# A change to a kernel

A Trainium2 kernel in raw Bass. Each change is traced through the code before it is run; then its result is given, and at the end why.

## The inputs

From the reference program:

~~~python
D_MODEL = 2048
BATCH = 1
SEQ = 256
DEPTH = 2
D_MIX = D_MODEL
ATTN_WIDTH = D_MIX // 2
ATTN_HEAD_DIM = 128
ATTN_HEADS = ATTN_WIDTH // ATTN_HEAD_DIM
ROPE_DIM = ATTN_HEAD_DIM // 4
ROPE_THETA = 500000.0
MOBA_BLOCK = 256
MOBA_TOPK = 3
Q_CHUNK = 16
SSD_WIDTH = D_MIX - ATTN_WIDTH
SSD_HEAD_DIM = 64
SSD_HEADS = SSD_WIDTH // SSD_HEAD_DIM
SSD_GROUPS = 2
SSD_STATE = 128
SSD_CONV = 4
SSD_CHUNK = 128
CONV_DIM = SSD_WIDTH + 2 * SSD_GROUPS * SSD_STATE
IN_DIM = 3 * ATTN_WIDTH + SSD_WIDTH + CONV_DIM + SSD_HEADS
D_FF = 4 * D_MODEL
NORM_EPS = 1e-6
kernel_name = "hymba_moba_ssd_sandwich_trunk"
_drawn_inputs = setup_inputs
def setup_inputs(seed: int = 0) -> dict:
    key = jax.random.key(seed)
    ks = jax.random.split(key, 18)
    f32 = jnp.float32
    def normal(k, shape, scale):
        return jax.random.normal(k, shape, f32) * scale
    def gain(k, shape):
        return 1.0 + 0.05 * jax.random.normal(k, shape, f32)
    x = jax.random.normal(ks[0], (BATCH, SEQ, D_MODEL), f32)
    offset = jax.random.randint(ks[1], (BATCH, 1), 0, 4096, dtype=jnp.int32)
    positions = offset + jnp.arange(SEQ, dtype=jnp.int32)[None, :]
    dt_init = jnp.exp(jax.random.uniform(ks[9], (DEPTH, SSD_HEADS), f32,
                                         math.log(1e-3), math.log(1e-1)))
    dt_bias = dt_init + jnp.log(-jnp.expm1(-dt_init))
    a_log = jnp.log(jax.random.uniform(ks[10], (DEPTH, SSD_HEADS), f32, 1.0, 16.0))
    return {
        "x": x,
        "positions": positions,
        "pre_mix_norm": gain(ks[2], (DEPTH, D_MODEL)),
        "post_mix_norm": gain(ks[3], (DEPTH, D_MODEL)),
        "pre_mlp_norm": gain(ks[4], (DEPTH, D_MODEL)),
        "post_mlp_norm": gain(ks[5], (DEPTH, D_MODEL)),
        "w_in": normal(ks[6], (DEPTH, D_MODEL, IN_DIM), D_MODEL ** -0.5),
        "conv_w": normal(ks[7], (DEPTH, SSD_CONV, CONV_DIM), SSD_CONV ** -0.5),
        "conv_b": normal(ks[8], (DEPTH, CONV_DIM), 0.01),
        "dt_bias": dt_bias,
        "a_log": a_log,
        "d_skip": gain(ks[11], (DEPTH, SSD_HEADS)),
        "attn_out_norm": gain(ks[12], (DEPTH, ATTN_WIDTH)),
        "ssd_out_norm": gain(ks[13], (DEPTH, SSD_WIDTH)),
        "w_out": normal(ks[14], (DEPTH, D_MIX, D_MODEL), D_MIX ** -0.5),
        "w_up": normal(ks[15], (DEPTH, D_MODEL, D_FF), D_MODEL ** -0.5),
        "w_down": normal(ks[16], (DEPTH, D_FF, D_MODEL), D_FF ** -0.5),
    }
def setup_inputs(seed=0):
    import zlib
    import numpy as np
    out = dict(_drawn_inputs(seed))
    spreads = {}
    factors = {'conv_b': 6.096}
    for name, (base, spread) in spreads.items():
        noise = np.random.default_rng([zlib.crc32(name.encode()), seed]).standard_normal(out[name].shape)
        drawn = base * np.exp(spread * noise) if base else spread * noise
        out[name] = __import__('jax').numpy.asarray(drawn.astype(out[name].dtype))
    for name, factor in factors.items():
        out[name] = (out[name] * factor).astype(out[name].dtype)
    return out
~~~

## The kernel

This version passes the check below. Parts that the changes do not touch are left out, as marked.

~~~python
# ... lines 1 to 4 stand in the diff
ALU = mybir.AluOpType
ACT = mybir.ActivationFunctionType
AX = mybir.AxisListType
F32 = mybir.dt.float32
F32R = mybir.dt.float32r
I32 = mybir.dt.int32
BF16 = mybir.dt.bfloat16
P = 128
DEPTH, D, SEQ, DFF = 2, 2048, 256, 8192
TT = SEQ // P
KT = D // P
HEADS, DH, ROPE, THETA = 8, 128, 32, 500000.0
HALF = ROPE // 2
AW = HEADS * DH
SH, SP_, SG, SN, TAPS = 16, 64, 2, 128, 4
SW = SH * SP_
# ... lines 21 to 23 left out
RING = 4
CK = 2
CB = 512
NC = KT // CK
W = CK * CB
WARM = 12
AHEAD = 3
B_XBC, B_Q, B_K, B_V, B_Z, B_OUT, B_MLP = 0, 3, 5, 7, 9, 11, 15
QUARTERS = 4
QB = DFF // QUARTERS // CB
NB = B_MLP + QUARTERS * 2 * QB
MIX_SLOTS = B_MLP * NC
COL_Q, COL_K, COL_V, COL_Z, COL_XBC = 0, AW, 2 * AW, 3 * AW, 3 * AW + SW
COL_DT = COL_XBC + CONV
NCT = CONV // P
G_MIX, G_MLP, G_ATTN, G_SSD = 0, KT, 2 * KT, 2 * KT + AW // P
G_TAP = G_SSD + SW // P
G_BIAS = G_TAP + TAPS * NCT
# ... lines 42 to 69 left out
NORM_BEFORE = {AHEAD: (0, 1), AHEAD + 1: (2, 3)}
NORM_BEHIND = {AHEAD + 2: (4,), AHEAD + 3: (5,), AHEAD + 4: (6,), AHEAD + 5: (7,)}
def is_first(q, i):
    return type(q) is int and type(i) is int and q == 0 and i == 0
def leaves(b):
    return NC * (b + 1) + AHEAD - 1
def trunk(nc, x, positions, pre_mix_norm, post_mix_norm, pre_mlp_norm, post_mlp_norm, w_in, conv_w,
          conv_b, dt_bias, a_log, d_skip, attn_out_norm, ssd_out_norm, w_out, w_up, w_down, out):
    ctx = ExitStack()
    with ctx:
        def sb(name, shape, dt=F32):
            return ctx.enter_context(nc.sbuf_tensor(name, shape, dt))
        raw = sb("raw", [P, RING, W])
        w_hi = sb("w_hi", [P, RING, W], F32R)
        w_lo = sb("w_lo", [P, RING, W], F32R)
        x_sb = sb("x_sb", [P, TT, D])
        a_both = sb("a_both", [P, KT, 2, SEQ], F32R)
        u_hi = sb("u_hi", [P, KT, SEQ], F32R)
        u_lo = sb("u_lo", [P, KT, SEQ], F32R)
        ybuf = sb("ybuf", [P, TT * D])
        xbcT = sb("xbcT", [P, NCT, SEQ])
# ... lines 91 to 94 left out
        convr = sb("convr", [P, 2, 2, TAPS - 1 + SEQ])
        wk = sb("wk", [P, 4, CB])
        cbm = sb("cbm", [P, TT * SG, P])
        wdt_both = sb("wdt_both", [P, 2 * KT * SH + P - 2 * SH], F32R)
# ... lines 99 to 104 left out
        cosT = sb("cosT", [ROPE, SEQ])
        sinT = sb("sinT", [ROPE, SEQ])
        inv_row = sb("inv_row", [P, SEQ])
# ... lines 108 to 124 left out
        wide = [ctx.enter_context(nc.psum_tensor(f"wide{i}", [P, 4, CB], F32)) for i in range(2)]
        acc = [[wide[0][:, 2 * i + j] for j in range(2)] for i in range(2)]
        M = [wide[1][:, i] for i in range(4)]
        down_acc = [acc[1], [M[2], M[3]]]
        a_hi, a_lo = a_both[:, :, 0], a_both[:, :, 1]
        qk = ybuf[:, :].rearrange("p (h s) -> p h s", s=SEQ)
# ... lines 131 to 134 left out
        rope_t = convr[0:ROPE, 0, :, TAPS - 1:]
        wdt = wk[:, 3, 0:KT * SH].rearrange("p (k n) -> p k n", n=SH)
        dtT = wk[:, 0, 0:SEQ]
        wdt_parts = wdt_both[:, 0:2 * KT * SH].rearrange("p (k a n) -> p k a n", a=2, n=SH)
# ... lines 139 to 141 left out
        tab_pos, tab_angle, tab_turn, tab_sin = (tab[:, i * SEQ:(i + 1) * SEQ] for i in range(1, 5))
# ... lines 143 to 149 left out
        diag = wk[:, 1, 0:SEQ].rearrange("p (t n) -> p t n", t=TT)
        junk = cbm[:, :, :].rearrange("p a n -> p (a n)")
        up_banks = 2 * QB * QUARTERS
        per = dict(
            hi_ready=NB * NC,
            split_done=NB * NC,
            mm_done=NB * NC,
            x_ready=16,
            xT_mm=16, xT_hi=16, xT_ready=16,
            x_ms=1, x_inv=1,
# ... lines 160 to 165 stand in the diff
            sega_hi=8, sega_ready=8, seg_mm=8, sege_ready=8, segm_ready=8, yd_mm=8, yoff_mm=2,
            y_added=4, yoff_mul=2, yoff_added=2,
            rope_swapped=8, rope_mul=8, rope_cos=8, rope_ready=8,
            score_mm=4, nmax_ready=4, probs_ready=4, pt_mm=4, pt_a=4, pt_v=4, pv_mm=4, attn_out=4,
            attn_ms=1, attn_inv=1, attn_ready=1, attnT_mm=4, attnT_hi=4, attnT_ready=4,
# ... lines 171 to 181 left out
        sem = {n: ctx.enter_context(nc.semaphore(n)) for n in per}
        raw_landed = [ctx.enter_context(nc.semaphore(f"raw_landed{s}")) for s in range(RING)]
        acc_free = [ctx.enter_context(nc.semaphore(f"acc_free{i}")) for i in range(2)]
        names = ["const_step", "const_ready", "ident_ready", "prm_landed", "out_norms_landed", "row_landed", "row_ready", "pos_landed",
                 "table_step", "table_angle", "table_sin", "table_ready", "prm_mm", "prm_copied",
                 "out_landed"]
        x_landed = [ctx.enter_context(nc.semaphore(f"x_landed{c}")) for c in range(4)]
        once = {n: ctx.enter_context(nc.semaphore(n)) for n in names}
        def upto(name, l, n):
# ... lines 191 to 204 stand in the diff
            n = SH // SG
            return a[:, g * n:(g + 1) * n].unsqueeze(2).broadcast_to([P, n, SP_])
        def four(a):
            return a.rearrange("p (h n) -> p h n", h=4)
        block = ctx.enter_context(nc.Block())
# ... lines 210 to 214 left out
            engine.dma_start(probs[r0:r0 + n, 0:DEPTH * P].rearrange("r (l n) -> r l n", n=P),
                             a.rearrange("l (r n) -> r l n", n=P)).then_inc(once[landed], 16)
        @block.sync
        def _(sp):
            def load(b, c, src):
# ... lines 220 to 234 stand in the diff
                    with sp.Fori(0, QB) as i:
                        load_block(l * NB + q * (2 * QB) + i + B_MLP, w_up, l, 0, q * (QB * CB) + i * CB)
                    with sp.Fori(0, QB) as i:
                        load_block(l * NB + q * (2 * QB) + i + (B_MLP + QB), w_down, l, q * (QB * CB), i * CB)
            for c in range(AHEAD):
                load(DEPTH * NB, c, w_in[0, c * CK * P:(c + 1) * CK * P, COL_XBC:COL_XBC + CB])
            for c in range(4):
                for t in range(TT):
                    sp.wait_ge(*upto("x_ready", DEPTH, 2 * c + t + 1))
                    sp.dma_start(out[0, t * P:(t + 1) * P, c * CB:(c + 1) * CB],
                                 x_sb[:, t, c * CB:(c + 1) * CB]).then_inc(once["out_landed"], 16)
            for s in range(RING):
                sp.wait_ge(raw_landed[s], 16 * (2 * DEPTH * NB + (1 if s < AHEAD else 0)))
            sp.wait_ge(once["out_landed"], 16 * 4 * TT)
        @block.gpsimd
        def _(pool):
            step, ready = once["const_step"], once["const_ready"]
            pool.memset(ident[:], 0.0).then_inc(step, 1)
            pool.memset(sq[:], 0.0).then_inc(sem["mm_done"], RING)
            pool.memset(ysq[:], 0.0).then_inc(acc_free[0], 2)
            pool.memset(minus_half[:], -0.5).then_inc(acc_free[1], 2)
# ... lines 256 to 272 left out
            pool.memset(convr[:, :, :, 0:TAPS - 1], 0.0).then_inc(ready, 1)
# ... lines 274 to 292 left out
            pool.tensor_copy(wdt_both[:, 2 * KT * SH:], wdt_w).then_inc(ready, 1)
# ... lines 294 to 296 left out
            pool.tensor_scalar(cosT[:], tab_turn, -2.0, 1.0, ALU.mult, ALU.add).then_inc(once["table_ready"], 1)
# ... lines 298 to 301 left out
            with pool.Fori(0, DEPTH) as l:
# ... lines 303 to 305 left out
                pool.wait_ge(sem["mm_done"], RING + chunk(l * NB, 0))
                pool.dma_start(wdt, w_in[bass.ds(l, 1), :, COL_DT:COL_DT + SH]
# ... lines 308 to 339 left out
                pool.wait_ge(*upto("xT_ready", l, 16))
                pool.tensor_copy(row[:].rearrange("p i n -> p (i n)"),
                                 row_all[:].rearrange("p l i n -> p (l i n)")[:, bass.ds(l * (3 * SH) + 3 * SH, 3 * SH)])
                pool.tensor_copy(prm[:], prm_next[:].rearrange("p l n -> p (l n)")[:, bass.ds(l * NPRM, NPRM)])\
# ... lines 344 to 346 left out
        def _(act):
            act.dma_start(tab_pos.bitcast(I32), positions[0].partition_broadcast(ROPE))\
                .then_inc(once["pos_landed"], 16)
            load_parameters(act, "prm_landed", G_MIX, KT, pre_mix_norm)
            load_parameters(act, "prm_landed", G_MLP, KT, pre_mlp_norm)
            load_x(act, 0)
            act.wait_ge(sem["split_done"], RING)
            act.activation(tab_first, mx[0:ROPE, :], ACT.Sin).then_inc(once["table_sin"], 1)
            def round_hi(b, c):
                act.wait_ge(raw_landed[c % RING], (b * (NC // RING) + c // RING + 1) * 16)
                act.wait_ge(sem["mm_done"], chunk(b, c) + 1)
                act.activation(w_hi[:, c % RING], raw[:, c % RING], ACT.Copy).then_inc(sem["hi_ready"], 1)
            round_hi(0, 0)
            act.wait_ge(once["prm_mm"], DEPTH)
            act.activation(prm[:], M[2][:, 0:NPRM], ACT.Copy).then_inc(sem["prm_ready"], 1)
# ... lines 362 to 367 left out
            with act.Fori(0, DEPTH) as l:
# ... lines 369 to 374 left out
                def load_gain(gains):
                    act.dma_start(zg[:], gains[bass.ds(l, 1)].rearrange("a n -> (a n)").partition_broadcast(P))\
                        .then_inc(sem["gain_landed"], 16)
                def x_hi(n, j, gain):
                    act.wait_ge(*upto("xT_mm", l, 8 * n + j + 1))
                    for kk in range(2):
                        k = 2 * j + kk
                        ins = act.activation(a_hi[:, k], M[j % 4][:, kk * SEQ:(kk + 1) * SEQ], ACT.Copy,
# ... lines 383 to 388 left out
                def norm_turn(n, slot, gain, split):
# ... lines 390 to 394 left out
                    if AHEAD <= slot < AHEAD + 4:
                        x_squares(n, slot - AHEAD)
                def to_hi(name, n, j, bank, gain):
                    act.wait_ge(*upto(name + "_mm", l, n))
                    for kk in range(2):
                        k = 2 * j + kk
                        ins = act.activation(u_hi[:, k], M[bank][:, kk * SEQ:(kk + 1) * SEQ], ACT.Copy,
                                             scale=prm[:, gain + k:gain + k + 1])
                    ins.then_inc(sem[name + "_hi"], 1)
                act.wait_ge(*upto("prm_ready", l, 1))
# ... lines 405 to 410 stand in the diff
                    if slot == leaves(0):
                        act.wait_ge(*upto("diag_mm", l, 1))
                        act.activation(inv_row[:], M[0][:, 0:SEQ], ACT.Copy).then_inc(sem["inv_row_ready"], 1)
                    if slot == AD_DT:
                        act.wait_ge(*upto("dt_abs", l, 1))
# ... lines 416 to 422 left out
                    for i in range(3):
                        if slot == leaves(i) + 3:
                            act.wait_ge(*upto("conv_step", l, 16 * (i + 1)))
                            act.activation(xbcT[:, 4 * i:4 * i + 4], xbcT[:, 4 * i:4 * i + 4], ACT.Silu)\
                                .then_inc(sem["silu_ready"], 1)
                    for i in range(TT * SG):
                        if slot == AD_XTOK + i:
                            t, g = divmod(i, SG)
                            act.wait_ge(*upto("xtok_mm", l, i + 1))
                            act.activation(x_tok[:, t, g * CB:(g + 1) * CB], M[i][:], ACT.Copy)\
                                .then_inc(sem["xtok_ready"], 1)
                    if slot == AD_CB:
                        act.wait_ge(*upto("btok_mm", l, 1))
                        act.activation(b_tok[:].rearrange("p g n -> p (g n)"), M[0][:, 0:SG * SN], ACT.Copy)\
                            .then_inc(sem["btok_ready"], 1)
                    if slot == AD_STATE:
                        act.wait_ge(*upto("state_mm", l, 1))
                        act.activation(wk[:, 2], M[0][:], ACT.Copy)
                        act.activation(wk[:, 3], M[3][:], ACT.Copy).then_inc(sem["state_ready"], 1)
# ... lines 442 to 447 left out
                    for p in range(4):
# ... lines 449 to 459 left out
                        if slot == AD_PT[p]:
                            act.wait_ge(*upto("pt_mm", l, p + 1))
                            act.activation(probsT[:, 0:3 * P], M[1][:, 0:3 * P], ACT.Copy).then_inc(sem["pt_a"], 1)
                    for i in range(2):
                        if slot == leaves(B_V + i):
                            act.wait_ge(*through(l, B_V + i))
                            for t in range(TT):
                                act.activation(v_tok[:, t, i * CB:(i + 1) * CB], acc[(B_V + i) % 2][t][:], ACT.Copy,
                                               scale=st[:, X_INV, t:t + 1]).then_inc(acc_free[(B_V + i) % 2], 1)
                    for g in range(SG):
                        if slot == leaves(B_Z + g):
                            act.wait_ge(*through(l, B_Z + g))
                            for t in range(TT):
                                act.activation(zs[:, t, g * CB:(g + 1) * CB], acc[(B_Z + g) % 2][t][:], ACT.Silu,
                                               scale=st[:, X_INV, t:t + 1]).then_inc(acc_free[(B_Z + g) % 2], 1)
                        if slot == leaves(B_Z + g) + 1:
# ... lines 476 to 492 left out
                    for i in range(4):
                        if slot == leaves(B_OUT + i):
                            for t in range(TT):
                                first = (i, t) == (3, 0)
                                act.wait_ge(*(upto("tile_done", l, 1) if first else through(l, B_OUT + i)))
                                a = acc[(B_OUT + i) % 2][t]
                                square(a[:], ysq[:, t, i:i + 1])
                def up_pair(q, i):
                    for j in range(2):
# ... lines 502 to 509 left out
                        if first:
                            assert squares[0] == SQ_X1
                            act.wait_ge(*left(l, B_MLP - 1, 2))
                            load_gain(post_mlp_norm)
                        act.wait_ge(sem["mm_done"], RING + chunk(b + 1, 0))
# ... lines 515 to 518 left out
                        for k in range(2):
                            n = q * (2 * QB) + i * 4 + (2 * j + k)
                            act.wait_ge(*upto("u_sq", l, n + 3))
                            u = u_hi[:, 8 * i + 4 * j + 2 * k:8 * i + 4 * j + 2 * k + 2] if type(i) is int else \
                                u_hi[:, bass.ds(i * 8 + (4 * j + 2 * k), 2)]
                            act.activation(u.rearrange("p k s -> p (k s)"), wk[:, 2 + k], ACT.Copy)\
                                .then_inc(sem["u_hi_ready"], 1)
                def down_pair(q, i):
                    for j in range(2):
                        b = l * NB + q * (2 * QB) + i * 2 + (B_MLP + QB + j)
                        for c in range(AHEAD, NC):
                            round_hi(b, c)
                        for c in range(AHEAD):
# ... lines 532 to 540 left out
                with act.Fori(0, QUARTERS - 1) as q:
                    with act.Fori(0, QB // 2) as i:
                        down_pair(q, i)
                    with act.Fori(0, QB // 2) as i:
# ... lines 545 to 549 left out
        def _(pe):
# ... lines 551 to 556 left out
            def take(b, c):
                pe.wait_ge(sem["split_done"], RING + 1 + chunk(b, c))
            def token_chunk(c, banks, s_hi, s_lo, tile_first=False):
                for i in range(CK * TT):
                    kk, t = (i % CK, i // CK) if tile_first else (i // TT, i % TT)
                    k = c * CK + kk
                    wh, wl = (w[:, c % RING, kk * CB:(kk + 1) * CB] for w in (w_hi, w_lo))
                    o = banks[t]
# ... lines 565 to 567 left out
                    ins = pe.matmul(o, sl, wh, start=False, stop=(k == KT - 1))
                    if tile_first and i == CK - 1:
                        ins.then_inc(sem["tile_done"], 1)
                ins.then_inc(sem["mm_done"], 1)
            def feature_chunk(c, par, lo_ready=None):
                def o(m):
                    return acc[par][m // 2][:, m % 2 * SEQ:(m % 2 + 1) * SEQ]
                def w(a, kk, m):
                    return a[:, c % RING, kk * CB + m * P:kk * CB + (m + 1) * P]
                if lo_ready:
                    for kk in range(CK):
                        k = c * CK + kk
                        for m in range(CB // P):
                            pe.matmul(o(m), w(w_hi, kk, m), a_hi[:, k], start=(k == 0 and m % 2 == 0), stop=False,
                                      skip_group_check=True)
                            pe.matmul(o(m), w(w_lo, kk, m), a_hi[:, k], start=False, stop=False,
                                      skip_group_check=True)
                    pe.wait_ge(*lo_ready)
                    for kk in range(CK):
                        for m in range(CB // P):
                            ins = pe.matmul(o(m), w(w_hi, kk, m), a_lo[:, c * CK + kk], start=False, stop=False,
                                            skip_group_check=True)
                    ins.then_inc(sem["mm_done"], 1)
                    return
                for kk in range(CK):
                    k = c * CK + kk
                    for m in range(CB // P):
                        pe.matmul(o(m), w(w_hi, kk, m), a_hi[:, k], start=(k == 0 and m % 2 == 0), stop=False,
                                  skip_group_check=True)
# ... lines 597 to 602 stand in the diff
                    return a[:, c % RING, kk * CB + m * P:kk * CB + (m + 1) * P]
                if lo_ready:
                    take(b, c)
                    for kk in range(CK):
                        k = c * CK + kk
                        for m in range(CB // P):
                            pe.matmul(wide[j][:, m, 0:SEQ], w(w_hi, kk, m), a_hi[:, k], start=(k == 0), stop=False,
                                      skip_group_check=True)
                            pe.matmul(wide[j][:, m, 0:SEQ], w(w_lo, kk, m), a_hi[:, k], start=False, stop=False,
                                      skip_group_check=True)
                    pe.wait_ge(*lo_ready)
                    for kk in range(CK):
                        for m in range(CB // P):
                            ins = pe.matmul(wide[j][:, m, SEQ:2 * SEQ], w(w_hi, kk, m), a_lo[:, c * CK + kk],
                                            start=False, stop=False, skip_group_check=True)
                    ins.then_inc(sem["mm_done"], 1)
                    return
                pe.wait_ge(sem["hi_ready"], chunk(b, c) + 1)
                for kk in range(CK):
                    k = c * CK + kk
                    for m in range(CB // P):
                        pe.matmul(wide[j][:, m], w(w_hi, kk, m), a_both[:, k].rearrange("p a s -> p (a s)"),
                                  start=(k == 0), stop=False, skip_group_check=True)
                take(b, c)
                for kk in range(CK):
                    k = c * CK + kk
                    for m in range(CB // P):
                        ins = pe.matmul(wide[j][:, m, 0:SEQ], w(w_lo, kk, m), a_hi[:, k], start=False,
                                        stop=(k == KT - 1), skip_group_check=True)
                ins.then_inc(sem["mm_done"], 1)
            with pe.Fori(0, DEPTH) as l:
                def x_turn(n, j):
                    if j % 2 == 0:
                        pe.wait_ge(*upto("x_ready", l, 8 * n + j + 2))
                    if j >= 4:
                        pe.wait_ge(*upto("xT_ready", l, 8 * n + j - 3))
                    for kk in range(2):
                        for t in range(TT):
                            k = 2 * j + kk
                            ins = pe.transpose(M[j % 4][:, kk * SEQ + t * P:kk * SEQ + (t + 1) * P],
                                               x_sb[:, t, k * P:(k + 1) * P], ident[:])
                    ins.then_inc(sem["xT_mm"], 1)
                def inv_row_and_dt():
# ... lines 646 to 651 left out
                    o = M[1][:, 0:SEQ]
                    for k in range(KT):
                        w = wdt_both[:, k * 2 * SH:k * 2 * SH + P]
                        pe.matmul(o, w, a_hi[:, k], start=(k == 0), stop=False)
                        ins = pe.matmul(o, w, a_lo[:, k], start=False, stop=(k == KT - 1))
# ... lines 657 to 662 left out
                def decays():
                    pe.wait_ge(*upto("adt_ready", l, 1))
                    pe.wait_ge(*upto("inv_row_ready", l, 1))
# ... lines 666 to 668 left out
                def x_tokens(i):
                    t, g = divmod(i, SG)
# ... lines 671 to 721 left out
                def scores(p):
# ... lines 723 to 727 left out
                    for hh in range(2):
                        h = 2 * p + hh
                        o = M[0][:, hh * SEQ:(hh + 1) * SEQ]
                        pe.matmul(o, qk[:, h, P:SEQ], qk[:, HEADS + h], start=(hh == 0), stop=False,
                                  skip_group_check=True)
                        pe.matmul(o[:, P:SEQ], ident_b[:], cmask[:], start=False, stop=True,
                                  skip_group_check=True)
                    for hh in range(2):
                        h = 2 * p + hh
                        o = M[3][:, hh * P:(hh + 1) * P]
                        pe.matmul(o, qk[:, h, 0:P], qk[:, HEADS + h, 0:P], start=(hh == 0), stop=False,
                                  skip_group_check=True)
                        ins = pe.matmul(o, ident_b[:], cmask[:], start=False, stop=True, skip_group_check=True)
# ... lines 741 to 752 left out
                def values(p):
                    pe.wait_ge(*upto("pt_a", l, p + 1))
                    pe.wait_ge(*upto("pt_v", l, p + 1))
                    pe.wait_ge(*left(l, B_V + p // 2, 2))
# ... lines 757 to 766 left out
                def attn_turn(j):
# ... lines 768 to 771 left out
                    for kk in range(2):
                        for t in range(TT):
                            ins = pe.transpose(M[ATTNT_BANK[j]][:, kk * SEQ + t * P:kk * SEQ + (t + 1) * P],
                                               attn[:, 2 * j + kk, t, :], ident[:])
                    ins.then_inc(sem["attnT_mm"], 1)
                def ssd_turn(j):
# ... lines 778 to 782 left out
                    for kk in range(2):
                        for t in range(TT):
                            k = 2 * j + kk
                            ins = pe.transpose(M[SSDT_BANK[j]][:, kk * SEQ + t * P:kk * SEQ + (t + 1) * P],
                                               ys[:, t, k * P:(k + 1) * P], ident[:])
                    ins.then_inc(sem["ssdT_mm"], 1)
                def stay_warm():
                    for _ in range(WARM):
                        pe.matmul(M[0][:, 0:P], ident[:], ident[:], start=True, stop=True)
                stay_warm()
                x_turn(0, 0)
# ... lines 794 to 811 stand in the diff
                        token_chunk(c, acc[b % 2], u_hi, u_lo, slot == MIX_SLOTS - 1)
                    for j in NORM_PE.get(slot, ()):
                        x_turn(0, j)
                    if slot == PE_DT:
                        inv_row_and_dt()
# ... lines 817 to 842 left out
                def up_pair(q, i):
                    for j in range(2):
# ... lines 845 to 849 left out
                        if first:
                            pe.wait_ge(*left(l, B_OUT + 2, 2))
                            pe.wait_ge(*left(l, B_OUT + 3, 2))
                        pe.wait_ge(*up_left(l, j, q * (QB // 2) + i, 0))
                        pe.wait_ge(*down_left(l, j, q * (QB // 2), 0))
                        for c in range(NC):
                            b = l * NB + q * (2 * QB) + i * 2 + (B_MLP + j)
                            hi_first = first and c == 0
                            pe.wait_ge(*upto("xT_hi" if hi_first else "xT_ready", l, 8 + c + 1))
                            wide_chunk(c, j, b, upto("xT_ready", l, 8 + 1) if hi_first else None)
# ... lines 860 to 862 left out
                def down_pair(q, i):
                    for j in range(2):
                        pe.wait_ge(*up_left(l, j, (q + 1) * (QB // 2), 0))
                        pe.wait_ge(*down_left(l, j, q * (QB // 2) + i, 0))
                        for c in range(NC):
                            take(l * NB + q * (2 * QB) + i * 2 + (B_MLP + QB + j), c)
                            pe.wait_ge(*upto("u_ready", l, q * (2 * QB) + (c + 1)))
                            last = type(q) is int and (i, j, c) == (QB // 2 - 1, 1, NC - 1)
# ... lines 871 to 873 left out
                with pe.Fori(0, QUARTERS - 1) as q:
                    with pe.Fori(0, QB // 2) as i:
                        down_pair(q, i)
                    with pe.Fori(0, QB // 2) as i:
# ... lines 878 to 881 left out
        def _(dve):
            dve.memset(mx[:], 0.0).then_inc(sem["split_done"], RING)
# ... lines 884 to 889 left out
            def split_lo(b, c):
                dve.wait_ge(sem["hi_ready"], chunk(b, c) + 1)
                dve.tensor_tensor(w_lo[:, c % RING], raw[:, c % RING], w_hi[:, c % RING].bitcast(F32),
                                  ALU.subtract).then_inc(sem["split_done"], 1)
# ... lines 894 to 919 left out
            with dve.Fori(0, DEPTH) as l:
# ... lines 921 to 925 left out
                def x_lo(n, j, gain):
                    dve.wait_ge(*upto("xT_hi", l, 8 * n + j + 1))
                    for kk in range(2):
                        k = 2 * j + kk
                        ins = dve.scalar_tensor_tensor(a_lo[:, k], M[j % 4][:, kk * SEQ:(kk + 1) * SEQ],
                                                       prm[:, gain + k:gain + k + 1], a_hi[:, k].bitcast(F32),
                                                       ALU.mult, ALU.subtract)
                    ins.then_inc(sem["xT_ready"], 1)
                def x_mean(squares):
                    dve.wait_ge(*upto("squared", l, squares))
                    link(dve.tensor_reduce(st[:, X_SUM], sq[:], AX.X, ALU.add))
                    dve.tensor_scalar(st[:, X_MS], st[:, X_SUM], 1.0 / D, EPS, ALU.mult, ALU.add)\
                        .then_inc(sem["x_ms"], 1)
                def to_lo(name, n, j, bank, gain):
                    dve.wait_ge(*upto(name + "_hi", l, n))
                    for kk in range(2):
                        k = 2 * j + kk
                        ins = dve.scalar_tensor_tensor(u_lo[:, k], M[bank][:, kk * SEQ:(kk + 1) * SEQ],
# ... lines 944 to 946 left out
                def y_mean(squares):
                    dve.wait_ge(*upto("squared", l, squares))
                    link(dve.tensor_reduce(st[:, Y_SUM], ysq[:], AX.X, ALU.add))
                    if squares == SQ_Y0:
                        ins = dve.tensor_scalar(st[:, Y_MS], st[:, Y_SUM], 1.0 / D, EPS, ALU.mult, ALU.add)
                    else:
                        ins = dve.scalar_tensor_tensor(st[:, Y_MS], st[:, Y_SUM], 1.0 / D, st[:, X_EPS],
                                                       ALU.mult, ALU.add)
                    ins.then_inc(sem["y_ms"], 1)
                def update_x(n, c):
# ... lines 957 to 959 left out
                    for t in range(TT):
                        dve.wait_ge(*(upto("y_gained", l, 2 * c + t + 1) if n else left(l, B_OUT + c, t + 1)))
                        dve.scalar_tensor_tensor(x_sb[:, t, cols], y[:, t, cols], st[:, Y_INV, t:t + 1],
                                                 x_sb[:, t, cols], ALU.mult, ALU.add).then_inc(sem["x_ready"], 1)
                def norm_turn(n, slot, gain, split):
                    for j in NORM_BEFORE.get(slot, ()):
                        if n and slot == AHEAD:
# ... lines 967 to 969 left out
                    if n and slot in (AHEAD, AHEAD + 1):
                        update_x(0, slot - AHEAD + 2)
                    for j in NORM_BEHIND.get(slot, ()):
                        x_lo(n, j, gain)
                def dt_steps():
                    dve.wait_ge(*upto("dt_turned", l, 1))
                    dve.wait_ge(*upto("x_inv", l, 1))
                    for t in range(TT):
                        for part in range(2):
                            src = M[1][:, t * P + part * SH:t * P + (part + 1) * SH]
                            link(dve.scalar_tensor_tensor(dts[:, DT_IN, t], src, st[:, X_INV, t:t + 1],
                                                          dts[:, DT_IN, t] if part else row[:, 0],
                                                          ALU.mult, ALU.add))
# ... lines 983 to 985 left out
                    link(dve.tensor_scalar(dts[:, DT_TMP], dts[:, DT_EXP], 2.0, None, ALU.add))
# ... lines 987 to 990 left out
                    for k in (15, 13, 11, 9, 7, 5, 3):
                        link(dve.scalar_tensor_tensor(dts[:, DT], dts[:, DT], 1.0 / k, dts[:, DT_S2],
                                                      ALU.add, ALU.mult))
                    link(dve.scalar_tensor_tensor(dts[:, DT], dts[:, DT], 1.0, dts[:, DT_S], ALU.add, ALU.mult))
                    link(dve.tensor_scalar(dts[:, DT_TMP], dts[:, DT_IN], 0.0, None, ALU.max))
                    link(dve.scalar_tensor_tensor(dts[:, DT], dts[:, DT], 2.0, dts[:, DT_TMP], ALU.mult, ALU.add))
                    dve.wait_ge(*upto("row_exp", l, 1))
                    link(dve.scalar_tensor_tensor(dts[:, A_DT], dts[:, DT], -1.0,
                                                  row[:, 1].unsqueeze(1).broadcast_to([P, TT, SH]),
                                                  ALU.mult, ALU.mult))
                    dve.tensor_copy(adt_hi[:], dts[:, A_DT]).then_inc(sem["adt_hi_ready"], 1)
                    dve.wait_ge(*upto("adt_hi_ready", l, 1))
                    dve.tensor_tensor(adt_lo[:], dts[:, A_DT], adt_hi[:].bitcast(F32), ALU.subtract)\
# ... lines 1004 to 1010 stand in the diff
                            n = n0 + 2 * (TAPS - 1 - tap) + m
                            src = convr[:, k, m, tap:tap + SEQ]
                            wt = prm[:, G_TAP + tap * NCT + ct:G_TAP + tap * NCT + ct + 1]
                            if tap == TAPS - 1:
                                ins = dve.tensor_scalar(xbcT[:, ct], src, wt, prm[:, G_BIAS + ct:G_BIAS + ct + 1],
                                                        ALU.mult, ALU.add)
                            else:
                                dve.wait_ge(*upto("conv_step", l, n - 1))
                                ins = dve.scalar_tensor_tensor(xbcT[:, ct], src, wt, xbcT[:, ct],
                                                               ALU.mult, ALU.add)
                            ins.then_inc(sem["conv_step"], 1)
                def two(a):
                    return a.rearrange("p (m s) -> p m s", m=2)
                inv_two = inv_row[:].unsqueeze(1).broadcast_to([P, 2, SEQ])
                dve.wait_ge(*upto("prm_ready", l, 1))
                for slot in range(AHEAD, MIX_SLOTS + AHEAD):
# ... lines 1027 to 1033 stand in the diff
                    if slot == AHEAD + 4:
                        x_mean(SQ_X0)
                    if slot == AD_DIAG:
                        dve.wait_ge(*upto("x_inv", l, 1))
                        for t in range(TT):
                            ins = dve.tensor_scalar(diag[:, t], ident[:], st[:, X_INV, t:t + 1], None, ALU.mult)
                        ins.then_inc(sem["diag_ready"], 1)
# ... lines 1041 to 1057 stand in the diff
                    if slot == AD_DT:
                        dt_steps()
                    if slot == AD_XDT:
                        for i in range(TT * SG):
                            t, g = divmod(i, SG)
# ... lines 1063 to 1082 left out
                    for j in range(4):
                        if slot == AD_Y[j]:
                            t, g = divmod(j, SG)
                            dve.wait_ge(*upto("yd_mm", l, 2 * j + 2))
                            ysg = ys[:, t, g * CB:(g + 1) * CB]
                            dve.tensor_tensor(ysg, ysg, M[3 * g][:], ALU.add).then_inc(sem["y_added"], 1)
                            if t:
# ... lines 1090 to 1095 left out
                                dve.tensor_tensor(ysg, ysg, wk[:, 2 + g], ALU.add).then_inc(sem["yoff_added"], 1)
                    for r in range(8):
                        if slot == AD_ROPE[r]:
                            dve.stream_shuffle(rope_t, qk[0:ROPE, 2 * r:2 * r + 2],
# ... lines 1100 to 1102 left out
                            dve.tensor_tensor(rope_t, rope_t,
                                              sinT[:].unsqueeze(1).broadcast_to([ROPE, 2, SEQ]), ALU.mult)\
                                .then_inc(sem["rope_mul"], 1)
                        if slot == AD_ROPE[r] + 1:
                            dve.wait_ge(*upto("rope_mul", l, r + 1))
                            dve.wait_ge(*upto("rope_cos", l, r + 1))
                            rot = qk[0:ROPE, 2 * r:2 * r + 2]
                            dve.tensor_tensor(rot, rot, rope_t, ALU.add).then_inc(sem["rope_ready"], 1)
                    for p in range(4):
                        if slot == AD_SOFT[p]:
                            dve.wait_ge(*upto("score_mm", l, p + 1))
                            mxv = mx[:].rearrange("p (h t) -> p h t", t=TT)
                            link(dve.tensor_reduce(mxv[:, :, 1], two(M[0][:]), AX.X, ALU.max))
                            link(dve.tensor_reduce(mxv[:, :, 0], two(M[3][:, 0:2 * P]), AX.X, ALU.max))
# ... lines 1117 to 1127 left out
                    if slot == AD_ATTN_NORM:
                        dve.wait_ge(*upto("squared", l, SQ_A))
                        dve.tensor_scalar(st[:, A_MS], ssq[:, 0], 1.0 / AW, EPS, ALU.mult, ALU.add)\
# ... lines 1131 to 1137 left out
                    for g in range(SG):
                        ms, inv = (S0_MS, S0_INV) if g == 0 else (S1_MS, S1_INV)
                        if slot == leaves(B_Z + g):
                            dve.wait_ge(*left(l, B_Z + g, 2))
# ... lines 1142 to 1156 left out
                    for i in range(4):
                        if slot == leaves(B_OUT + i):
                            if i == 0:
                                dve.wait_ge(*upto("gain_landed", l, 16))
                            for t in range(TT):
# ... lines 1162 to 1165 left out
                                dve.tensor_tensor(y[:, t, cols], acc[(B_OUT + i) % 2][t][:], zg[:, cols], ALU.mult)\
                                    .then_inc(acc_free[(B_OUT + i) % 2], 1)
# ... lines 1168 to 1212 left out
                def down_pair(q, i):
                    for j in range(2):
# ... lines 1215 to 1223 left out
                        for t in range(TT):
# ... lines 1225 to 1228 left out
                            else:
                                dve.wait_ge(sem["mm_done"], RING + chunk(b + 1, 0))
                            dve.tensor_tensor(yp, yp, down_acc[j][t], ALU.add).then_inc(sem[f"down_left{j}"], 1)
# ... lines 1232 to 1268 left out
~~~

## The check

Each version is built for the chip and then run in the instruction-level simulator with its race detector on. The run must end, and the outputs must be finite and agree with the reference within bounds. A version can fail by a data race, a semaphore race, a deadlock, NaN or inf, wrong values, a read of memory that it has not written, or a refusal by the build. The simulator fills memory that was never written with NaN and refuses most reads of bytes that still belong to an earlier tile.

## Change 1, to the kernel above

~~~diff
--- before.py
+++ after.py
@@ -1,4 +1,5 @@
 from contextlib import ExitStack
+import itertools
 import numpy as np
 import concourse.bass as bass
 from concourse import mybir
@@ -160,6 +161,7 @@
             diag_ready=1, diag_mm=1, inv_row_ready=1,
             prm_ready=1, wdt_landed=16, wdt_hi_ready=1, wdt_ready=1,
             dt_mm=1, dtT_ready=1, dt_turned=1, dt_abs=1, dt_exp=1, row_exp=1, adt_hi_ready=1, adt_ready=1, decay_mm=1, decay_ready=1,
+            right_half=12, half_scaled=12,
             conv_step=48, silu_ready=3,
             xtok_mm=4, xtok_ready=4, skip_done=4, xdt_ready=4, xdd_ready=2,
             btok_mm=1, btok_ready=1, cb_mm=1, cbm_ready=1, state_mm=1, state_ready=1,
@@ -191,14 +193,29 @@
             return sem[name], l * per[name] + n
         def chunk(b, c):
             return b * NC + c
+        def half_through(l, b, k):
+            return sem["mm_done"], RING + chunk(l * NB + b, 0) + NC // 2 * (k + 1)
+        def half_left(l, b, k):
+            return acc_free[1 - k], l * per_acc[1 - k] + 2 + 2 * b + (2 if k else 0)
+        def half(b, k):
+            return 2 * (b - 1) + k + 1
+        def half_slot(b, k):
+            return NC * b + NC // 2 * (k + 1) + AHEAD - 1
         def through(l, b):
             return sem["mm_done"], RING + chunk(l * NB + b + 1, 0)
+        per_acc = [2 * (1 + (B_V - 1) + (B_MLP - B_V) // 2), 2 * ((B_V - 1) + (B_MLP - B_V) // 2)]
         def left(l, b, n):
-            return acc_free[b % 2], 2 * (l * ((B_MLP + 1 - b % 2) // 2) + b // 2) + 2 + n
+            before = 0 if b == 0 else 2 * (B_V - 1 + (b - B_V) // 2) + (0 if b % 2 else 2)
+            return acc_free[b % 2], l * per_acc[b % 2] + before + 2 + n
         def up_left(l, j, pairs, n):
             return sem[f"up_left{j}"], l * per["up_left0"] + 2 * pairs + 2 + n
         def down_left(l, j, pairs, n):
             return sem[f"down_left{j}"], l * per["down_left0"] + 2 * pairs + 2 + n
+        def half_home(b, k):
+            r = (b - B_Q) * 2 + k
+            return convr[:, k, :, TAPS - 1:] if b < B_Q else qk[:, 2 * r:2 * r + 2]
+        def pair(i):
+            return wide[0][:, 2 * i:2 * i + 2]
         def heads8(a, t, g):
             return a[:, t, g * CB:(g + 1) * CB].rearrange("p (h n) -> p h n", h=SH // SG)
         def per_head(a, g):
@@ -220,15 +237,26 @@
                 sp.wait_ge(sem["split_done"], chunk(b, c) + 1)
                 sp.dma_start(raw[:, c % RING].rearrange("p (k n) -> p k n", k=CK),
                              src.rearrange("(k p) n -> p k n", p=P)).then_inc(raw_landed[c % RING], 16)
+            def load_halves(b, w, l, c0):
+                for c in range(NC):
+                    k, c4 = divmod(c, NC // 2)
+                    sp.wait_ge(sem["split_done"], chunk(b, c) + 1)
+                    sp.dma_start(raw[:, c % RING].rearrange("p (k n) -> p k n", k=2 * CK),
+                                 w[l, c4 * 2 * CK * P:(c4 + 1) * 2 * CK * P, bass.ds(c0 + k * SEQ, SEQ)]
+                                 .rearrange("(k p) n -> p k n", p=P)).then_inc(raw_landed[c % RING], 16)
             def load_block(b, w, l, r0, c0):
                 for c in range(NC):
                     load(b, c, w[l, bass.ds(r0 + c * CK * P, CK * P), bass.ds(c0, CB)])
             load_parameters(sp, "prm_landed", G_TAP, TAPS * NCT, conv_w.rearrange("l k n -> l (k n)"))
             load_parameters(sp, "prm_landed", G_BIAS, NCT, conv_b)
             with sp.Fori(0, DEPTH) as l:
-                for b0, n, c0 in ((B_XBC, B_Q - B_XBC, COL_XBC), (B_Q, B_OUT - B_Q, COL_Q)):
-                    with sp.Fori(0, n) as i:
-                        load_block(l * NB + b0 + i, w_in, l, 0, i * CB + c0)
+                load_block(l * NB + B_XBC, w_in, l, 0, COL_XBC)
+                with sp.Fori(0, B_Q - B_XBC - 1) as i:
+                    load_halves(l * NB + (B_XBC + 1) + i, w_in, l, i * CB + (COL_XBC + CB))
+                with sp.Fori(0, B_V - B_Q) as i:
+                    load_halves(l * NB + B_Q + i, w_in, l, i * CB + COL_Q)
+                with sp.Fori(0, B_OUT - B_V) as i:
+                    load_block(l * NB + B_V + i, w_in, l, 0, i * CB + COL_V)
                 with sp.Fori(0, B_MLP - B_OUT) as i:
                     load_block(l * NB + B_OUT + i, w_out, l, 0, i * CB)
                 with sp.Fori(0, QUARTERS) as q:
@@ -405,6 +433,13 @@
                 for slot in range(AHEAD, MIX_SLOTS + AHEAD):
                     b, c = divmod(slot, NC)
                     norm_turn(0, slot, G_MIX, lambda: round_hi(l * NB + b, c))
+                    for i, k in itertools.product(range(1, B_V), range(2)):
+                        if slot == half_slot(i, k):
+                            act.wait_ge(*half_through(l, i, k))
+                            if i in (B_XBC + 1, B_XBC + 2):
+                                act.wait_ge(*upto("conv_step", l, 16 * (i - 1) + 8 * (k + 1)))
+                            act.activation(half_home(i, k), pair(1 - k)[:, :, SEQ:2 * SEQ], ACT.Copy)\
+                                .then_inc(sem["right_half"], 1)
                     if slot == AD_DIAG:
                         act.wait_ge(*upto("wdt_landed", l, 16))
                         act.activation(wdt_hi, wdt, ACT.Copy).then_inc(sem["wdt_hi_ready"], 1)
@@ -597,6 +632,24 @@
                         pe.matmul(o(m), w(w_hi, kk, m), a_lo[:, k], start=False, stop=False, skip_group_check=True)
                         ins = pe.matmul(o(m), w(w_lo, kk, m), a_hi[:, k], start=False, stop=(k == KT - 1),
                                         skip_group_check=True)
+                ins.then_inc(sem["mm_done"], 1)
+            def half_chunk(c, b):
+                k, c4 = divmod(c, NC // 2)
+                banks = acc[1 - k]
+                def w(a, kk, m):
+                    return a[:, c % RING, kk * SEQ + m * P:kk * SEQ + (m + 1) * P]
+                pe.wait_ge(sem["hi_ready"], chunk(b, c) + 1)
+                for kk in range(2 * CK):
+                    kt = c4 * 2 * CK + kk
+                    for m in range(2):
+                        pe.matmul(banks[m], w(w_hi, kk, m), a_both[:, kt].rearrange("p a s -> p (a s)"),
+                                  start=(kt == 0), stop=False, skip_group_check=True)
+                take(b, c)
+                for kk in range(2 * CK):
+                    kt = c4 * 2 * CK + kk
+                    for m in range(2):
+                        ins = pe.matmul(banks[m][:, 0:SEQ], w(w_lo, kk, m), a_hi[:, kt], start=False,
+                                        stop=(kt == KT - 1), skip_group_check=True)
                 ins.then_inc(sem["mm_done"], 1)
             def wide_chunk(c, j, b, lo_ready=None):
                 def w(a, kk, m):
@@ -794,18 +847,26 @@
                 x_turn(0, 1)
                 for slot in range(MIX_SLOTS):
                     b, c = divmod(slot, NC)
-                    if c == 0:
+                    if 0 < b < B_V:
+                        if c == 0:
+                            pe.wait_ge(*(half_left(l, b - 1, 0) if b > 1 else (acc_free[1], l * per_acc[1] + 2)))
+                        if c == NC // 2:
+                            pe.wait_ge(*(half_left(l, b - 1, 1) if b > 1 else left(l, 0, 2)))
+                    elif c == 0:
                         pe.wait_ge(*left(l, b, 0))
                     if slot == 0:
                         pe.wait_ge(*down_left(l, 0, 0, 0))
                         pe.wait_ge(*down_left(l, 1, 0, 0))
-                    take(l * NB + b, c)
+                    if b == 0 or b >= B_V:
+                        take(l * NB + b, c)
                     if b == 0:
                         pe.wait_ge(*upto("xT_ready" if c else "xT_hi", l, c + 1))
                     if b == B_OUT:
                         pe.wait_ge(*(upto("attnT_ready", l, c + 1) if c < 4 else upto("ssdT_ready", l, c - 3)))
-                    if b < B_V:
-                        feature_chunk(c, b % 2, upto("xT_ready", l, 1) if slot == 0 else None)
+                    if b == 0:
+                        feature_chunk(c, 0, upto("xT_ready", l, 1) if slot == 0 else None)
+                    elif b < B_V:
+                        half_chunk(c, l * NB + b)
                     elif b < B_OUT:
                         token_chunk(c, acc[b % 2], a_hi, a_lo)
                     else:
@@ -1004,7 +1065,7 @@
                         .then_inc(sem["adt_ready"], 1)
                 def conv(b, k):
                     n0 = 16 * b + 8 * k
-                    dve.wait_ge(*left(l, b, k + 1))
+                    dve.wait_ge(*(upto("half_scaled", l, half(b, k)) if b else left(l, 0, k + 1)))
                     for tap in range(TAPS - 1, -1, -1):
                         for m in range(2):
                             ct = 4 * b + 2 * k + m
@@ -1027,7 +1088,7 @@
                     b, c = divmod(slot, NC)
                     if slot in AD_ROPE:
                         r = AD_ROPE.index(slot)
-                        dve.wait_ge(*left(l, B_Q + r // 2, r % 2 + 1))
+                        dve.wait_ge(*upto("half_scaled", l, half(B_Q + r // 2, r % 2)))
                         if r:
                             dve.wait_ge(*upto("rope_ready", l, r))
                     norm_turn(0, slot, G_MIX, lambda: split_lo(l * NB + b, c))
@@ -1041,17 +1102,22 @@
                         dve.wait_ge(*upto("wdt_hi_ready", l, 1))
                         dve.tensor_tensor(wdt_lo, wdt, wdt_hi.bitcast(F32), ALU.subtract)\
                             .then_inc(sem["wdt_ready"], 1)
-                    for i in range(B_V):
-                        if slot == leaves(i):
-                            dve.wait_ge(*through(l, i))
-                            dve.wait_ge(*upto("inv_row_ready", l, 1))
-                            for k in range(2):
-                                r = (i - B_Q) * 2 + k
-                                dst = convr[:, k, :, TAPS - 1:] if i < B_Q else qk[:, 2 * r:2 * r + 2]
-                                dve.tensor_tensor(dst, two(acc[i % 2][k][:]), inv_two, ALU.mult)\
-                                    .then_inc(acc_free[i % 2], 1)
-                        if i < B_Q and slot in (leaves(i) + 1, leaves(i) + 2):
-                            conv(i, slot - leaves(i) - 1)
+                    if slot == leaves(0):
+                        dve.wait_ge(*through(l, 0))
+                        dve.wait_ge(*upto("inv_row_ready", l, 1))
+                        for k in range(2):
+                            dve.tensor_tensor(convr[:, k, :, TAPS - 1:], two(acc[0][k][:]), inv_two, ALU.mult)\
+                                .then_inc(acc_free[0], 1)
+                    for i, k in itertools.product(range(1, B_V), range(2)):
+                        if slot == half_slot(i, k):
+                            dst = half_home(i, k)
+                            dve.wait_ge(*upto("right_half", l, half(i, k)))
+                            dve.tensor_tensor(dst, pair(1 - k)[:, :, 0:SEQ], dst, ALU.add).then_inc(acc_free[1 - k], 2)
+                            dve.wait_ge(*half_left(l, i, k))
+                            dve.tensor_tensor(dst, dst, inv_two, ALU.mult).then_inc(sem["half_scaled"], 1)
+                    for i, k in itertools.product(range(B_Q), range(2)):
+                        if slot == leaves(i) + 1 + k:
+                            conv(i, k)
                     if slot == AD_DTT:
                         dve.wait_ge(*upto("dt_mm", l, 1))
                         dve.tensor_copy(dtT, M[1][:, 0:SEQ]).then_inc(sem["dtT_ready"], 1)
~~~

### Trace

1. The hunks, in the diff's order.
 - Import of `itertools`.
 - `per`: new semaphores `right_half=12`, `half_scaled=12`.
 - Helpers: `half_through`, `half_left`, `half`, `half_slot`, `per_acc`, a rewritten `left`, `half_home`, `pair`.
 - SP: `load_halves` for blocks 1..6, `load_block` for block 0 and for V, Z.
 - ACT: copies columns SEQ..2·SEQ of a bank pair into `convr`/`qk`, incrementing `right_half`.
 - PE: `half_chunk` into `acc[1 - k]`; new bank waits; `take` moved inside.
 - DVE: `conv` and rope wait on `half_scaled`; block 0 evacuated alone; blocks 1..6 by add, then scale.

2. Weight layout. Here NC = 8, CK = 2, W = 1024. For c = 0, k = 0 and c4 = 0: rows 0..511, columns c0..c0+255, placed as `(k n)` with four row tiles of 256. c = 3 takes rows 1536..2047; c = 4 has k = 1, rows 0..511, columns c0+256. PE reads `kk * SEQ + m * P`, with `kt = c4 * 2 * CK + kk` running 0..15 in each half. The two sides agree. The source columns: block 1 starts at COL_XBC+CB, block 3 at COL_Q, block 7 at COL_V = 2·AW, which equals the former COL_Q + 4·512. Trips 2, 4 and 4 cover blocks 1–2, 3–6, 7–10.

3. Is the sum complete? The matmul with moving `a_both` puts w_hi·a_hi in columns 0..255 and w_hi·a_lo in 256..511; w_lo·a_hi is added to 0..255. Left plus right is the old three-term product. `start=(kt == 0)` comes once per bank and covers its 512 columns; by the Trainium skill's PSUM page the clear covers that whole 2 KiB bank, so nothing of the other bank's group is lost. Output size is 512 fp32, one bank exactly. Feature order: the old `o(m)` used m = 2k + m', the new one column k·256 + m'·128, so `convr[:, k, m']` and head 2r + m' are unchanged.

4. Weight ring. `half_chunk` waits `hi_ready` ≥ chunk+1, where `round_hi` adds one per chunk in order from 0; the w_lo matmuls follow `take`. `mm_done` rises by one at the last w_lo matmul, and TensorE matmuls complete in program order per the Trainium skill. `round_hi` for chunk n then waits for chunk n−4. SP's `split_done` wait has the same value as in `load`. All raw, hi and lo reuse is covered.

5. Does `acc_free` count correctly? Per layer, `acc_free[0]` gets 2 from block 0, 12 from the six k = 1 halves, 8 from blocks 8, 10, 12, 14: 22 = 2·(1+6+4). `acc_free[1]` gets 12 + 8 = 20. With the initial 2: `half_left(0,1,0)` = 4 on `acc_free[1]`; `half_left(0,1,1)` = 6 on `acc_free[0]`, after 2+2+2; `half_left(0,6,1)` = 16. `left(0,7,0)` = 14, `left(0,8,0)` = 16, `left(0,9,0)` = 16, `left(0,14,2)` = 24 = 2+22. Layer 1 starts from 22 and 24. These are exact.
 `left` for b = 1..6 would now be wrong, for instance `left(0,3,1)` gives 11. No printed call uses those blocks: `conv` uses b = 0 only, rope uses `half_scaled`. The omitted lines cannot be examined for another caller.

6. Bank reuse. PE block 1, c = 0 writes `acc[1]`; block 0 used `acc[0]` only. The wait `l * per_acc[1] + 2` covers the previous layer's projections, and slot 0 waits for both `down_left`. c = 4 writes `acc[0]` after `left(l, 0, 2)`. Block 2 c = 0 waits for `half_left(l,1,0)`, c = 4 for `half_left(l,1,1)`; block 7 c = 0 needs 14, block 8 needs 16. Can ACT and DVE meet in a bank? DVE waits `right_half`, incremented when the ACT copy completes, and PE waits on the DVE add. The three are serial on each pair, while PE works in the other pair.

7. DVE read-after-write: the add carries `.then_inc(acc_free[1 - k], 2)`, then `dve.wait_ge(*half_left(l, i, k))` stands before the multiply on `dst`. That value includes this very add, and no other increment can supply it because later writers of the pair wait for it. The Trainium skill warns that DVE order alone does not make such a read safe; the wait does.

8. WAR on `convr`. ACT for block 1, k = 0 waits `conv_step` 8, k = 1 waits 16; block 2 waits 24 and 32. `conv(b,k)` ends at 16b+8k+8, so the matching half has been fully read. `conv(1,0)` runs at slot 19, after the scales at 14 and 18. The pad columns 0..2 are not written by ACT.
 For rope, the wait stands before the half code of its slot. The former wait had to be met by DVE's own increment at `leaves`, also later in the slot body, so `AD_ROPE[r]` lies beyond `leaves(B_Q + r // 2)`, and the new increment falls no later.

9. ACT is a new writer of `ybuf` through `qk`, at slots 30..58. In layer 1 the old content is `y`. DVE reads `y` in `update_x` and increments `x_ready`; PE waits on it before `x_turn`, ACT waits `xT_mm`. The order holds. Whether `tab` shares these bytes is in omitted lines and is left open. `inv_row` is read by DVE after the wait at slot 10; ACT rewrites it only after `diag_mm`, which rests on DVE's later `diag_ready`.

10. Deadlock? PE slot 12 now needs block 0 evacuated, formerly needed only at slot 16. DVE does that in slot 10 after `inv_row_ready`, which needs PE's diag matmuls. In the passing code DVE already blocked there before splitting chunk 11, so those matmuls precede PE slot 11; no new cycle arises.
 For slot 14: ACT waits PE chunk 11 and `conv(0,0)` at DVE slot 11. For 18: PE chunk 15 and DVE slot 12. For 22: PE chunk 19 and DVE slot 19. PE 16 needs DVE 14, PE 20 needs DVE 18; last, PE 60 needs nothing beyond block 7's order, and ACT 58 waits chunk 55, already fed. All edges point backwards. One edge is tighter: at slot s ACT waits chunk s−3, one more than the ring requires, so PE side work at s−4 must not need ACT at s. Those schedule constants are omitted.

11. Operand legality. The ACT input is PSUM [P,2,256] across two banks, output SBUF of the same shape. The DVE add has one PSUM input and one SBUF input; the multiply has two SBUF inputs starting at partition 0. All fp32 and aligned. ACT reads PSUM legally and DVE takes at most one PSUM tensor, as the Trainium skill requires. Loop names i, k do not touch b, c used in the lambdas.

12. Weighing. No fault is met in the printed lines. The riskiest new access is the ACT write into `convr`/`qk` ahead of DVE's in-place sum; `conv_step`, `right_half` and the `half_left` wait close it. What remains is an omitted caller of `left`, an omitted alias of `ybuf`, or an omitted schedule slot. The forecast is that the version passes.

Verdict before the run: it passes the check (chance of passing: 80 in 100).

### Result

The version passed the check. It also gave the right result on a Trainium2 chip.

## Why change 1 passed

A near version deadlocked:

~~~text
DeadlockException: Deadlock detected!
simulate(): machine quiescent with 31 timeline(s) still parked — deadlock:
  core 0 I-10190: parked on SemWait { wait: SyncWait { sync_type: semaphore, id: 101, ant_name: Some("split_done"), wait_mode: sem_ge_reg, wait_value: None, wait_reg: Some("SP_tmp_160") }, receive_overhead_ns: 0 }
  core 0 I-1148: parked on SemWait { wait: SyncWait { sync_type: semaphore, id: 128, ant_name: Some("conv_step"), wait_mode: sem_ge_reg, wait_value: None, wait_reg: Some("Activation_tmp_1145") }, receive_overhead_ns: 8 }
[cut]
~~~

From that version to this one:

~~~diff
--- before.py
+++ after.py
@@ -1116,6 +1116,7 @@
                             dve.wait_ge(*half_left(l, i, k))
                             dve.tensor_tensor(dst, dst, inv_two, ALU.mult).then_inc(sem["half_scaled"], 1)
-                        if i < B_Q and slot in (leaves(i) + 1, leaves(i) + 2):
-                            conv(i, slot - leaves(i) - 1)
+                    for i, k in itertools.product(range(B_Q), range(2)):
+                        if slot == leaves(i) + 1 + k:
+                            conv(i, k)
                     if slot == AD_DTT:
                         dve.wait_ge(*upto("dt_mm", l, 1))
~~~

The place where this most easily breaks is the first convolution's issue on DVE. Block 0 left the evacuation loop, which now starts at 1, yet `conv(0, 0)` and `conv(0, 1)` must still be issued. The separate loop `for i, k in itertools.product(range(B_Q), range(2))` with `if slot == leaves(i) + 1 + k` does this, once for each half.

With `leaves(0)` = 10, DVE runs them at slots 11 and 12, raising `conv_step` to 8 and 16. ACT asks for 16 at slot 13, before `ACT.Silu`, then for 8 at slot 14, before it overwrites `convr`. Both are fed by earlier DVE slots.

The near version's test sat inside the `range(1, B_V)` loop. Block 0 was never convolved, and blocks 1 and 2 would have been convolved once per k, so 64 steps a layer instead of 48. The message shows an Activation instruction parked on `conv_step`; the slot 13 wait is the first printed one in ACT's order. DVE could not reach slot 19, its first `conv`, since slot 14 needs `right_half` from ACT. `hi_ready` stopped, then `split_done`, where SP is parked.

The deciding rule comes from the code and message: every awaited count needs an increment that can run.

The trace in hindsight. Step 10 decided the case: it put `conv(0,0)` at DVE slot 11 and the next need at slot 12, with ACT waiting at 14 and 18; all recount correctly. It did not quote the `range(B_Q)` loop and passed over the earlier ACT wait for 16 at slot 13, which slot 12 also meets. Step 8's AD_ROPE order and step 10's diag order were inferred from the passing code, as those constants are left out. The pass settles, for this run, the open doubts about an unseen caller of `left`, the `tab` alias and the omitted slots; the chip result is also right.

To carry over. When a loop that evacuates banks is narrowed to skip its first block, check that every other statement once driven by that loop is still issued for the skipped block, and once per item, by counting its semaphore against the earliest wait.
